# A change to a kernel

A Trainium2 kernel in raw Bass. Each change is traced through the code before it is run; then its result is given, and at the end why.

## The inputs

From the reference program:

~~~python
D_MODEL = 2048
BATCH = 1
SEQ = 256
DEPTH = 2
MIX = D_MODEL
HALF = MIX // 2
HEAD_DIM = 128
N_HEADS = HALF // HEAD_DIM
POOL_WINDOWS = (2, 4, 8, 16)
POOL_GROUPS = len(POOL_WINDOWS)
POOL_GW = HALF // POOL_GROUPS
MOBA_BLOCK = 256
MOBA_TOPK = 3
MOBA_Q_CHUNK = 64
DSA_TOPK_MAX = 256
DSA_IDX_HEADS = 8
DSA_IDX_DIM = 64
DSA_Q_CHUNK = 128
CONV_WIDTH = 31
N_EVEN = (DEPTH + 1) // 2
N_ODD = DEPTH // 2
EVEN_WIDTHS = (HALF, HALF, HALF, HALF, MIX)
EVEN_IN = 4 * HALF + MIX
ODD_WIDTHS = (HALF, HALF, HALF, DSA_IDX_HEADS * DSA_IDX_DIM, DSA_IDX_HEADS, DSA_IDX_DIM, HALF, HALF, MIX)
ODD_IN = 5 * HALF + DSA_IDX_HEADS * DSA_IDX_DIM + DSA_IDX_HEADS + DSA_IDX_DIM + MIX
EPS = 1e-6
NEG_INF = -1e30
kernel_name = 'hybrid_pool_moba_dsa_conformer_trunk'
_drawn_inputs = setup_inputs
def setup_inputs(seed: int = 0) -> dict:
    key = jax.random.key(seed)
    ks = jax.random.split(key, 18)
    f32 = jnp.float32
    def nrm(k, shape, s):
        return jax.random.normal(k, shape, f32) * s
    return {
        'x': nrm(ks[0], (BATCH, SEQ, D_MODEL), 1.0),
        'c': nrm(ks[1], (BATCH, D_MODEL), 1.0),
        'norm_g': 1.0 + nrm(ks[2], (DEPTH, D_MODEL), 0.02),
        'ada_w': nrm(ks[3], (DEPTH, D_MODEL, 3 * D_MODEL), 0.5 * D_MODEL ** -0.5),
        'ada_b': nrm(ks[4], (DEPTH, 3 * D_MODEL), 0.02),
        'w_out': nrm(ks[5], (DEPTH, MIX, D_MODEL), MIX ** -0.5),
        'ev_w_in': nrm(ks[6], (N_EVEN, D_MODEL, EVEN_IN), D_MODEL ** -0.5),
        'pool_w': nrm(ks[7], (N_EVEN, POOL_GROUPS, POOL_GW, POOL_GW), POOL_GW ** -0.5),
        'pool_scale': 1.0 + nrm(ks[8], (N_EVEN, HALF), 0.1),
        'moba_qn': 1.0 + nrm(ks[9], (N_EVEN, HEAD_DIM), 0.02),
        'moba_kn': 1.0 + nrm(ks[10], (N_EVEN, HEAD_DIM), 0.02),
        'od_w_in': nrm(ks[11], (N_ODD, D_MODEL, ODD_IN), D_MODEL ** -0.5),
        'dsa_qn': 1.0 + nrm(ks[12], (N_ODD, HEAD_DIM), 0.02),
        'dsa_kn': 1.0 + nrm(ks[13], (N_ODD, HEAD_DIM), 0.02),
        'conv_w': nrm(ks[14], (N_ODD, CONV_WIDTH, HALF), CONV_WIDTH ** -0.5),
        'conv_b': nrm(ks[15], (N_ODD, HALF), 0.02),
        'conv_ln_g': 1.0 + nrm(ks[16], (N_ODD, HALF), 0.02),
        'conv_ln_b': nrm(ks[17], (N_ODD, HALF), 0.02),
    }
def setup_inputs(seed=0):
    import zlib
    import numpy as np
    out = dict(_drawn_inputs(seed))
    spreads = {}
    factors = {'norm_g': 5.089,
     'ada_b': 2.986,
     'pool_scale': 3.602,
     'moba_qn': 8.0,
     'moba_kn': 8.0,
     'dsa_qn': 8.0,
     'dsa_kn': 8.0,
     'conv_b': 8.0,
     'conv_ln_g': 8.0,
     'conv_ln_b': 8.0}
    for name, (base, spread) in spreads.items():
        noise = np.random.default_rng([zlib.crc32(name.encode()), seed]).standard_normal(out[name].shape)
        drawn = base * np.exp(spread * noise) if base else spread * noise
        out[name] = __import__('jax').numpy.asarray(drawn.astype(out[name].dtype))
    for name, factor in factors.items():
        out[name] = (out[name] * factor).astype(out[name].dtype)
    return out
~~~

## The kernel

This version passes the check below. Parts that the changes do not touch are left out, as marked.

~~~python
from contextlib import ExitStack
import concourse.bass as bass
from concourse import mybir
F32 = mybir.dt.float32
F32R = mybir.dt.float32r
ALU = mybir.AluOpType
ACT = mybir.ActivationFunctionType
AX_X = mybir.AxisListType.X
P = 128
D_MODEL = 2048
SEQ = 256
HALF = D_MODEL // 2
KC = D_MODEL // P
HC = HALF // P
QT = SEQ // P
# ... lines 16 to 24 left out
U0, Q0, V0, G0, O0 = 0, 8, 24, 32, 48
AB1, QI1, KW1, Q1, V1, G1, O1 = 64, 80, 84, 85, 101, 109, 125
N_SLABS = 141
AHEAD = 2
K0, K1 = Q0 + 8, Q1 + 8
# ... lines 30 to 32 left out
FIRST = 4 * UNITS
# ... lines 34 to 39 left out
WIDE = (12, 8)
UNSPLIT = WIDE[0]
# ... lines 42 to 60 left out
def conv_plan():
    ops = [(2 * m + s, k) for m in range(HC // 2) for k in range(CONV_WIDTH) for s in range(2)]
    plan, n = {}, 0
    for w0, w1, taps in ((72, 86, 7), (86, 94, 8), (94, 98, 3), (98, 101, 8), (101, 102, 4), (102, 104, 7),
                         (104, 106, 4), (106, 110, 6)):
        for w in range(w0, w1):
            plan[w] = ops[n:n + taps]
            assert all(w > max(AB1 + 2 * j + 1, AB1 + WIDE[1] - 1) for j, _ in plan[w])
# ... lines 69 to 71 left out
def build(nc, xT, params, pool_w, w_slabs, ada_units, x1_dram, outT):
    ctx = ExitStack()
    with ctx:
        def sb(name, shape, dt=F32):
            return ctx.enter_context(nc.sbuf_tensor(name, shape, dt))
        def sem(name):
            return ctx.enter_context(nc.semaphore(name))
# ... lines 79 to 87 left out
        X = sb("X", [P, KC, SEQ])
        V = sb("V", [P, QT, HALF])
        Y = sb("Y", [P, HC, SEQ])
        U = sb("U", [P, HC, PAD + SEQ])
        T = sb("T", [P, 2, SEQ])
        SG = sb("SG", [P, 2, SEQ])
        SP = sb("SP", [P, 2, KEYS])
        PTs = sb("PTs", [P, 2, KEYS])
        KD = sb("KD", [P, QT, P])
# ... lines 97 to 100 left out
        ones = sb("ones", [P, P])
# ... lines 102 to 110 left out
        st = sb("st", [P, 5, 2 * KC])
        rr = sb("rr", [P, 2 * KC])
        nm = sb("nm", [P, 2, QT])
        ls = sb("ls", [P, 2, QT])
        rl = sb("rl", [P, 2, QT])
        m8 = sb("m8", [P, QT, 8])
        wi = sb("wi", [P, QT, IDX_HEADS])
        lnh = sb("lnh", [P, 2 * HC])
# ... lines 119 to 124 stand in the diff
        VX = V[:].rearrange("p a (b t) -> p (a b) t", t=SEQ)
        KT = X[:, HC:2 * HC, :].rearrange("p a t -> p (a t)").rearrange("p (q n) -> p q n", q=QT)
        PW = V[:].rearrange("p a (b c) -> p (a b) c", c=512).rearrange("p g (k n) -> p g k n", k=2)
        poolA, poolB = (t[:].rearrange("p a b -> p (a b)")[:, 0:2 * (SEQ + 16)].rearrange("p (c t) -> p c t", c=2)
                        for t in (SP, PTs))
        par_in, x_in, pw_in = sem("par_in"), sem("x_in"), sem("pw_in")
        raw_in = [sem(f"raw_in{i}") for i in range(4)]
        y_in = [sem(f"y_in{i}") for i in range(2)]
# ... lines 133 to 136 left out
        z_free = [sem(f"z_free{i}") for i in range(2)]
# ... lines 138 to 150 left out
        root_done = sem("root_done")
        diag_ready = sem("diag_ready")
        spread = sem("spread")
        rr_ready = sem("rr_ready")
        r_copied = sem("r_copied")
        q_read = sem("q_read")
        s_read = sem("s_read")
        xr_done = sem("xr_done")
# ... lines 159 to 165 stand in the diff
        gain_ready = sem("gain_ready")
        xr_in = [sem(f"xr_in{i}") for i in range(4)]
        store = [sem(f"store{i}") for i in range(4)]
        last_store = sem("last_store")
        d_ready, pool_mm, pool_out = sem("d_ready"), sem("pool_mm"), sem("pool_out")
        kdiag, kb_done, kmul = sem("kdiag"), sem("kb_done"), sem("kmul")
        ds_ready, scored, s_added, max_done = sem("ds_ready"), sem("scored"), sem("s_added"), sem("max_done")
        exp_done, p_scaled, pt_done, pt_copied = sem("exp_done"), sem("p_scaled"), sem("pt_done"), sem("pt_copied")
# ... lines 174 to 183 left out
        def run(eng, w0, w1, step):
            with eng.Fori(0, (w1 - w0) // 2) as t:
                step(w0, t)
                step(w0 + 1, t)
            if (w1 - w0) % 2:
                step(w1 - 1, None)
        def now(w, t):
            return w if t is None else w + 2 * t
        def unit_slot(n):
            return n % 8 if n < FIRST else n % 4
        def unit_uses(n, t):
            uses = n // 8 + 1 if n < FIRST else FIRST // 8 + (n - FIRST) // 4 + 1
            return uses if t is None else uses + t
# ... lines 197 to 208 left out
        def x_written(eng, layer, count):
            last = (O0, O1)[layer] + count - 1
            for w in (last - 1, last):
                eng.wait_ge(z_free[w % 2], w // 2 + 2)
# ... lines 213 to 216 left out
        def bank_uses(w, t):
            return w // 2 if t is None else w // 2 + t
# ... lines 219 to 225 left out
        def load_slab(eng, w, t):
            for half in range(2):
# ... lines 228 to 231 left out
                elif w > UNSPLIT:
                    eng.wait_ge(lo_done, 2 * now(w, t) + half + 1)
# ... lines 234 to 237 left out
                k0 = K0 if w < V0 else K1
                if k0 <= w < k0 + HC:
                    second = (w - k0) % 2
                    k = 8 * second + 4 * half
                    eng.dma_start(raw[:, slot].rearrange("p (a k) n -> p a (k n)", a=2),
                                  w_slabs[bass.ds(now(w - second, t), 2), :, k:k + 4, :]
                                  .rearrange("a p k n -> p a (k n)")).then_inc(raw_in[slot], 16)
                    continue
                eng.dma_start(raw[:, slot], w_slabs[bass.ds(now(w, t), 1), :, 8 * half:8 * half + 8, :]
                              .rearrange("a p k n -> p (a k) n")).then_inc(raw_in[slot], 16)
        @block.sync
        def _(sp):
# ... lines 250 to 252 left out
            def load_units(n, count, t):
                for u in range(count):
# ... lines 255 to 259 left out
                    sp.dma_start(unit_at(n + u), ada_units[bass.ds(unit, 1)].rearrange("a p n -> p (a n)"))\
# ... lines 261 to 282 left out
            def step(w, t):
                load_slab(sp, w + AHEAD, t)
                load_units(*units_at(w), t)
            for w0, w1 in ((13, 14), (14, 22), (22, 34), (34, 48), (48, 62), (62, 72),
                           (72, 91), (91, 99), (99, 110), (110, 125), (125, 131),
                           (131, 132), (132, N_SLABS - AHEAD)):
                if w0 in (13, 34, 62, 110, 131):
                    for w in range(w0, w1):
                        step(w, None)
                else:
                    run(sp, w0, w1, step)
            for j in range(KC - 4, KC):
                w = O1 + j
                sp.wait_ge(z_free[w % 2], w // 2 + 2)
# ... lines 297 to 299 left out
        def _(pool):
            n = [0]
            def own(ins):
                n[0] += 1
                ins.then_inc(pool_self, 1)
                pool.wait_ge(pool_self, n[0])
# ... lines 306 to 308 left out
            pool.memset(ones[:], 1.0).then_inc(const, 1)
            own(pool.memset(ident[:], 0.0))
            pool.affine_select(out=ident[:], in_=ident[:], compare_op=ALU.not_equal, fill=1.0, base=0,
                               pattern=[[-1, P]], channel_multiplier=1).then_inc(const, 1)
            pool.memset(U[:, :, 0:PAD], 0.0).then_inc(const, 1)
            pool.iota(rc[:], pattern=[[1, 16]], base=1, channel_multiplier=0,
                      allow_small_or_imprecise_dtypes=True).then_inc(const, 1)
            for c0, c1, q0 in ((0, P, 0), (P, KEYS, P)):
                own(pool.iota(D[:, c0:c1], pattern=[[1, c1 - c0]], base=-q0, channel_multiplier=-1,
                              allow_small_or_imprecise_dtypes=True))
                own(pool.affine_select(out=D[:, c0:c1], in_=D[:, c0:c1], compare_op=ALU.is_ge, fill=-BIG,
                                       base=q0, pattern=[[-1, c1 - c0]], channel_multiplier=1))
# ... lines 321 to 326 stand in the diff
                    a = HC * layer + h
                    if a >= 2:
                        pool.wait_ge(s_added, a - 1)
                    pool.tensor_scalar(DS[:, a % 2, :], mask[:], 2.0 ** -(h + 1), None, ALU.mult)\
                        .then_inc(ds_ready, 1)
            def load_x(layer, m):
                src = xT if layer == 0 else x1_dram
                if m >= 2:
                    pool.wait_ge(pv_done, HC * (layer + 1))
# ... lines 336 to 342 left out
                pool.dma_start(out, src[:, 4 * m:4 * m + 4, :]).then_inc(xr_in[m], 16)
            def add_square(j):
                pool.wait_ge(sq_done, KC + j + 1)
                if j == 0:
                    own(pool.tensor_copy(squares, T[:, 0, :]))
                else:
                    own(pool.tensor_tensor(squares, squares, T[:, j % 2, :], ALU.add))
                pool.sem_inc(stat_done, 1)
            def store_x(layer, m):
                x_written(pool, layer, 4 * (m + 1))
                pool.dma_start((x1_dram if layer == 0 else outT)[:, 4 * m:4 * m + 4, :],
                               X[:, 4 * m:4 * m + 4, :]).then_inc(store[m], 16)
            clear(2)
            clear(3)
# ... lines 357 to 362 stand in the diff
            slopes(0, range(0, 2))
            clear(7)
            slopes(0, range(2, HC))
            load_x(0, 2)
            load_x(0, 3)
            own(pool.memset(PTs[:, 0, :], 0.0))
            for c0, c1, q0 in ((0, P, 0), (P, KEYS, P)):
                pool.affine_select(out=PTs[:, 0, c0:c1], in_=PTs[:, 0, c0:c1], compare_op=ALU.is_ge,
                                   fill=NEG_INF, base=q0, pattern=[[-1, c1 - c0]],
# ... lines 372 to 375 left out
            add_square(1)
            clear(9)
            for m in range(3):
                for j in range(4 * m + 2, 4 * m + 6):
                    add_square(j)
                store_x(0, m)
            clear(10)
            store_x(0, 3)
# ... lines 384 to 389 stand in the diff
                pool.wait_ge(store[m], 16)
            load_x(1, 2)
            load_x(1, 3)
            load_x(1, 0)
            load_x(1, 1)
            for m in range(3):
                store_x(1, m)
            for m in range(3):
                pool.wait_ge(store[m], 32)
        @block.scalar
        def _(act):
# ... lines 401 to 403 left out
            def own(ins):
                n[0] += 1
                ins.then_inc(act_seq, 1)
                act.wait_ge(act_seq, n[0])
            def hi(w, t, halves=(0, 1)):
                for half in halves:
# ... lines 410 to 415 left out
                    if w >= UNSPLIT + 2:
                        act.wait_ge(pe_half, 2 * now(w, t) + half + 1)
                    act.activation(whi[:, slot], raw[:, slot], ACT.Copy).then_inc(hi_done, 1)
            def product(w, t):
                act.wait_ge(pe_half, 2 * now(w, t) + 2 + 4)
# ... lines 421 to 423 left out
            def square_x(i, j):
                if i >= 2:
                    act.wait_ge(stat_done, i - 1)
                act.activation(T[:, i % 2, :], X[:, j, :], ACT.Square).then_inc(sq_done, 1)
# ... lines 428 to 438 left out
                    act.wait_ge(xr_done, KC * layer + j + 1)
                    act.activation(hhi[:, j, :], X[:, j, :], ACT.Identity, bias=mod[:, col:col + 1])\
                        .then_inc(hhi_done, 1)
            def step_qk(w, t, q0, kind, layer):
                hi(w + AHEAD, t)
                evict_qk(w, t, q0, kind, layer)
            def evict_qk(w, t, q0, kind, layer):
                product(w, t)
# ... lines 447 to 452 stand in the diff
                if (w - k0) % 2:
                    product(w, None)
                    bank = Z[(k0 + pair) % 2]
                    act.activation(KT[:, :, 2 * P * pair:2 * P * (pair + 1)],
                                   bank[:].rearrange("p (a b) -> p a b", a=QT), ACT.Copy)
                    if pair:
                        b = (k0 + pair - 1) % 2
                        act.wait_ge(z_free[b], (k0 + 1 - b) // 2 + 1 + 2 * ((pair - 1) // 2 + 1))
                    for n in range(4):
                        q, h = n // 2, 2 * pair + n % 2
                        ins = act.activation(SG[:, q, n % 2 * P:(n % 2 + 1) * P], bank[:, n * P:(n + 1) * P],
                                             ACT.Square, accum_out=ksum[:, q, h:h + 1])
                    ins.then_inc(z_free[(k0 + pair) % 2], 2)
            def evict_v(w, v0, layer):
                pair = (w - v0) // 2
                if (w - v0) % 2:
                    product(w, None)
                    act.activation(V[:, :, 2 * P * pair:2 * P * (pair + 1)],
                                   Z[(v0 + pair) % 2][:].rearrange("p (a b) -> p a b", a=QT), ACT.Copy)\
                       .then_inc(z_free[(v0 + pair) % 2], 2)
            def tanh_gate(w, t, g0, layer):
                product(w, t)
                i = KC * layer + now(w, t) - g0
                if t is not None or i >= 2:
                    act.wait_ge(gated, i - 1)
                act.activation(T[:, w % 2, :], Z[w % 2][:, 0:SEQ], ACT.Tanh, scale=0.5).then_inc(tanh_done, 1)
            def round_gated(w, t, g0, layer):
                c = now(w, t) - g0
                act.wait_ge(gated, KC * layer + c + 1)
                act.activation(ghi[:, bass.ds(c, 1), :].rearrange("p a t -> p (a t)"), SG[:, w % 2, :],
# ... lines 483 to 487 left out
            def attend(layer, i):
                if 0 <= i + 2 < HC:
# ... lines 490 to 494 left out
                    for q in range(QT):
# ... lines 496 to 509 left out
                if 0 <= i < HC:
                    a = HC * layer + i
                    act.wait_ge(max_done, a + 1)
                    for q, (c0, c1) in enumerate(((0, P), (P, KEYS))):
# ... lines 514 to 526 left out
            for l in range(2):
                own(act.activation(qgain[:, l:l + 1], par[:, C_QK + 2 * l:C_QK + 2 * l + 1], ACT.Copy,
# ... lines 529 to 536 left out
            root(0, QT)
# ... lines 538 to 549 left out
            act.wait_ge(pe_half, 2 * WIDE[0] + 4)
            act.wait_ge(hlo_done, KC)
            for s in range(8):
                read = act.activation(U[:, s, PAD:PAD + SEQ], wide(s), ACT.Copy)
                if s < 4:
                    read.then_inc(z_free[s // 2], 3)
                else:
                    read.then_inc(s_read, 1)
                if s == 1:
                    hi(13, None)
            for i in range(4):
# ... lines 561 to 567 stand in the diff
            pool_evict(0)
            step_qk(15, None, Q0, "q", 0)
            for w in range(K0, V0):
                hi(w + AHEAD, None)
                evict_k(w, K0)
                if w < K0 + 2:
                    pool_evict(w - K0 + 1)
            for w in range(V0, G0 + 5):
                hi(w + AHEAD, None)
# ... lines 577 to 588 left out
            def square_new(j, t):
                w = O0 + j
                act.wait_ge(z_free[w % 2], bank_uses(w, t) + 2)
                act.wait_ge(stat_done, KC + now(j, t) - 1)
                act.activation(T[:, j % 2, :], flat(X[:, bass.ds(now(j, t), 1), :]), ACT.Square)\
# ... lines 594 to 607 left out
            root(2, QT)
# ... lines 609 to 618 left out
            def step_ab(w, t):
# ... lines 620 to 622 left out
                if w % 2 == 0:
                    if t is not None or pair > 0:
                        act.wait_ge(u_done, pair if t is None else pair + t)
                    act.activation(T[:, 0, :], Z[0][:, 0:SEQ], ACT.Copy, scale=0.5).then_inc(z_free[0], 1)
                else:
                    act.activation(T[:, 1, :], Z[1][:, 0:SEQ], ACT.Tanh, scale=0.5).then_inc(z_free[1], 1)
# ... lines 629 to 631 left out
            act.wait_ge(pe_half, 2 * (AB1 + WIDE[1]) + 4)
            for pair in range(4):
                half_a, tanh_b = (T, SG)[pair % 2][:, 0, :], (T, SG)[pair % 2][:, 1, :]
                if pair >= 2:
                    act.wait_ge(u_done, pair - 1)
                for out, s, func in ((half_a, 2 * pair, ACT.Copy), (tanh_b, 2 * pair + 1, ACT.Tanh)):
                    read = act.activation(out, wide(s), func, scale=0.5)
                    if pair < 2:
                        read.then_inc(z_free[pair], 2)
# ... lines 641 to 646 left out
            def step_qi(w, t):
                hi(w + AHEAD, t)
                product(w, t)
                act.activation(QI[:, bass.ds(now(w, t) - QI1, 1), :].rearrange("p a t -> p (a t)"),
                               Z[w % 2][:, 0:SEQ], ACT.Copy).then_inc(z_free[w % 2], 1)
# ... lines 652 to 654 left out
            act.activation(KW[:], Z[KW1 % 2][:, 0:SEQ], ACT.Copy).then_inc(z_free[KW1 % 2], 1)
            step_qk(85, None, Q1, "q", 1)
            for w in range(86, 94):
                if w < K1:
                    step_qk(w, None, Q1, "q", 1)
                else:
                    hi(w + AHEAD, None)
                    evict_k(w, K1)
# ... lines 663 to 668 left out
            for w in range(94, V1):
                hi(w + AHEAD, None)
                evict_k(w, K1)
# ... lines 672 to 679 left out
            for w in range(V1, 117):
                if w == 114:
                    root(4, QT)
# ... lines 683 to 705 left out
        def _(pe):
            for b in range(2):
                pe.sem_inc(z_free[b], 1)
            mm = nc.tensor.matmul
            def keep_warm(count, bank=PT):
                for _ in range(count):
                    mm(bank[:, 0:P], ones[:], ident[:], start=True, stop=True)
            def slab(w, t, ahi, alo, gated_last=None, between=None):
                out = Z[w % 2][:, 0:SEQ]
                pe.wait_ge(z_free[w % 2], bank_uses(w, t) + 1)
                for half in range(2):
                    s = half_slot(w, half)
                    pe.wait_ge(lo_done, 2 * now(w, t) + half + 1 + 4)
                    for k in range(8):
# ... lines 720 to 722 left out
                        mm(out, whi[:, s, k, :], ahi[:, c, :], start=(c == 0), stop=False)
                        mm(out, whi[:, s, k, :], alo[:, c, :], start=False, stop=False)
                        last = mm(out, wlo[:, s, k, :], ahi[:, c, :], start=False, stop=(c == KC - 1))
# ... lines 726 to 728 left out
            def slab_both(w, t, gated_last=None, between=None):
                out = Z[w % 2]
                pe.wait_ge(z_free[w % 2], bank_uses(w, t) + 1)
                for half in range(2):
                    s = half_slot(w, half)
                    pe.wait_ge(lo_done, 2 * now(w, t) + half + 1 + 4)
                    for k in range(8):
# ... lines 736 to 738 left out
                        if c:
                            mm(out[:, 0:SEQ], wlo[:, s, k, :], ghi[:, c, :], start=False, stop=False,
                               skip_group_check=True)
                        last = mm(out[:], whi[:, s, k, :], flat(both_g[:, c]), start=(c == 0), stop=(c == KC - 1),
                                  skip_group_check=True)
                        if c == 0:
                            mm(out[:, 0:SEQ], wlo[:, s, k, :], ghi[:, c, :], start=False, stop=False,
# ... lines 746 to 749 left out
            def wide_chunk(layer, w0, c):
                count = WIDE[layer]
                pe.wait_ge(hhi_done, KC * layer + c + 1)
                for s in range(count):
# ... lines 754 to 757 left out
                    mm(wide(s), whi[:, slot, k, :], hhi[:, c, :], start=(c == 0 and s % 2 == 0), stop=False,
                       skip_group_check=True)
                    mm(wide(s), wlo[:, slot, k, :], hhi[:, c, :], start=False, stop=False, skip_group_check=True)
                pe.wait_ge(hlo_done, KC * layer + c + 1)
                for s in range(count):
                    half, k = (count * c + s) // 8, (count * c + s) % 8
                    last = mm(wide(s), whi[:, half_slot(w0, half), k, :], hlo[:, c, :], start=False,
# ... lines 765 to 767 left out
            def unsplit_chunk(c):
                pe.wait_ge(h_done, c + 1)
                for s in range(WIDE[0]):
                    half, k = (WIDE[0] * c + s) // 8, (WIDE[0] * c + s) % 8
# ... lines 772 to 774 left out
                    last = mm(wide(s), raw[:, slot, k, :], X[:, c, :], start=(c == 0 and s % 2 == 0), stop=(c == KC - 1),
# ... lines 776 to 778 left out
            def slab_h(w, t):
                slab(w, t, hhi, hlo)
            def slab_g(w, t):
                slab(w, t, ghi, glo)
            def by_token(bank, chunk, first, last):
                for q in range(QT):
                    ins = mm(bank[:, q:q + 1], chunk[:, q * P:(q + 1) * P], ones[:, 0:1],
                             start=(first and q == 0), stop=last, skip_group_check=True)
                return ins
            def x_stat(i, runtime=None):
                pe.wait_ge(sq_done, (i if runtime is None else runtime) + 1)
                by_token(M, T[:, i % 2, :], i % KC == 0, i % KC == KC - 1).then_inc(stat_done, 1)
            def spread_token(i):
                pe.wait_ge(diag_ready, i + 1)
                for q in range(QT):
                    ins = mm(XB[:, q * P:(q + 1) * P], ones[:], KD[:, q, :], start=True, stop=True)
                ins.then_inc(spread, 1)
            def reduce_part(p, j, half=False):
# ... lines 797 to 799 left out
                        pe.wait_ge(mod_done, p)
                    if p >= 6:
                        pe.wait_ge(o_copied, HC if p < 10 else 2 * HC)
                ins = mm(O[:, j:j + 1], acc[:, p % 2, j * P:(j + 1) * P], ones[:, 0:1], start=True, stop=True)
                if j == HC - 1:
                    ins.then_inc(mod_sum, 1)
                return ins
            def reduce_piece(p):
                for j in range(HC):
# ... lines 809 to 820 stand in the diff
                pe.wait_ge(d_ready, g + 1)
                if g:
                    pe.wait_ge(pool_out, 2 * g)
                for o in range(2):
                    for k in range(2):
                        ins = mm(PT[:, o * SEQ:(o + 1) * SEQ], PW[:, g, k, o * P:(o + 1) * P],
                                 Y[:, 2 * g + k, :], start=(k == 0), stop=(k == 1))
                ins.then_inc(pool_mm, 1)
            def slab_v(w, v0, keys=False):
# ... lines 830 to 832 left out
                if not second:
                    pe.wait_ge(z_free[b], (v0 + 1 - b) // 2 + 1 + 2 * (pair // 2))
                for half in range(2):
                    s = half_slot(w, half)
                    pe.wait_ge(lo_done, 2 * w + half + 1 + 4)
                    for k in range(4):
# ... lines 839 to 843 left out
                        for q in range(QT):
# ... lines 845 to 847 left out
                            mm(out, hhi[:, c, tokens], upper, start=(c == 0 and q == 0), stop=False,
                               skip_group_check=True)
                            mm(out, hlo[:, c, tokens], upper, start=False, stop=False, skip_group_check=True)
                            last = mm(out, hhi[:, c, tokens], lower, start=False, stop=(c == KC - 1),
                                      skip_group_check=True)
                    last.then_inc(pe_half, 1)
            def attend(layer, v0, w):
                i = w - v0 - 3
                if 0 <= i + 1 < HC:
# ... lines 857 to 860 left out
                    for q in range(QT):
                        ins = nc.tensor.transpose(M[:, q * P:(q + 1) * P], KD[:, q, :], ident[:])
                    ins.then_inc(kb_done, 1)
                if 0 <= i < HC:
# ... lines 865 to 871 left out
                    mm(S[a % 2][:, 0:P], X[:, i, 0:P], keys[:, 0, :], start=True, stop=True)
                    mm(S[a % 2][:, P:KEYS].rearrange("p (a n) -> p a n", a=2), X[:, i, P:SEQ], keys,
# ... lines 874 to 885 left out
                if 0 <= i - 2 < HC:
# ... lines 887 to 889 left out
                    pe.wait_ge(z_free[b], (v0 + 1 - b) // 2 + 1 + 2 * (h // 4 + 1))
# ... lines 891 to 893 left out
                    mm(O[:, 0:SEQ], V[:, 0, h * P:(h + 1) * P], PTs[:, a % 2, 0:SEQ], start=True, stop=False)
                    mm(O[:, P:SEQ], V[:, 1, h * P:(h + 1) * P], PTs[:, a % 2, SEQ:KEYS],
                       start=False, stop=True).then_inc(pv_done, 1)
            def logits(hh):
                c, p0 = hh // 2, IDX_DIM * (hh % 2)
                keys = KW if p0 == 0 else KI
                if hh == 0:
                    pe.wait_ge(z_free[KW1 % 2], KW1 // 2 + 2)
# ... lines 902 to 906 left out
                mm(S[hh % 2][:, 0:P], QI[p0:p0 + IDX_DIM, c, 0:P], keys[p0:p0 + IDX_DIM, 0:P],
                   start=True, stop=True)
                mm(S[hh % 2][:, P:KEYS], QI[p0:p0 + IDX_DIM, c, P:SEQ], keys[p0:p0 + IDX_DIM, :],
# ... lines 910 to 922 left out
            for c in range(12):
                p = c // GROUP
                if c % GROUP == 0 and p not in halved:
# ... lines 926 to 928 left out
                    keep_warm(6, M)
                if c % GROUP == GROUP - 1 and p + 1 in halved:
                    reduce_half(p + 1, 0)
                if c % GROUP == 1 and p in halved:
                    reduce_half(p, 1)
                unsplit_chunk(c)
            unsplit_chunk(12)
            unsplit_chunk(13)
            pe.wait_ge(ada_done, UNITS * 4 + 4)
            for j in range(4, HC):
                reduce_part(3, j)
# ... lines 940 to 966 stand in the diff
                    reduce_piece(4)
            for w in range(V0, G0 + 5):
                if w == V0 + 4:
                    reduce_piece(5)
                if w < G0:
                    slab_v(w, V0)
                else:
                    slab_h(w, None)
# ... lines 975 to 977 left out
            run(pe, 37, 42, slab_h)
            slab(42, None, hhi, hlo, between=with_piece(6))
            run(pe, 43, O0, slab_h)
# ... lines 981 to 986 left out
            by_token(M, squares, True, False)
# ... lines 988 to 998 left out
                if c == 2 * GROUP:
                    reduce_piece(9)
                wide_chunk(1, AB1, c)
            run(pe, AB1 + WIDE[1], KW1, slab_h)
            slab_h(KW1, None)
            slab_h(85, None)
            pe.wait_ge(z_free[KW1 % 2], KW1 // 2 + 2)
            for q in range(QT):
# ... lines 1007 to 1018 stand in the diff
                    slab_v(w, V1)
                elif w == 113:
                    pe.wait_ge(ln_sq, 1)
                    slab(w, None, hhi, hlo, between=lambda c: c < HC and
                         by_token(XB, U[:, c, 0:SEQ], c == 0, c == HC - 1))
                    pe.sem_inc(var_mm, 1)
                else:
                    slab_h(w, None)
                attend(1, V1, w)
                if w == 110:
                    pe.wait_ge(conv_seq, N_TAPS)
                    for j in range(HC):
                        ins = mm(XB[:, 0:SEQ], ones[:], Y[:, j, :], start=(j == 0), stop=(j == HC - 1))
# ... lines 1032 to 1034 left out
            run(pe, 117, 124, slab_h)
# ... lines 1036 to 1042 left out
        def _(dve):
# ... lines 1044 to 1049 left out
            def lo(w, t, halves=(0, 1)):
                for half in halves:
                    s = half_slot(w, half)
                    dve.wait_ge(hi_done, 2 * now(w, t) + half + 1)
# ... lines 1054 to 1056 left out
            def add_units(first, count, t):
                for u in range(count):
# ... lines 1059 to 1063 left out
                    dve.scalar_tensor_tensor(acc[:, p % 2, :], unit_at(first + u), cact[:, bass.ds(k, 1)],
                                             acc[:, p % 2, :], ALU.mult, ALU.add).then_inc(ada_done, 1)
# ... lines 1066 to 1071 left out
            def half_units(first, count):
                for unit in range(first, first + count):
# ... lines 1074 to 1078 left out
                    seq(dve.scalar_tensor_tensor(out, unit_at(unit)[:, 0:half], cact[:, k:k + 1], out,
                                                 ALU.mult, ALU.add))
                    settle()
                    dve.scalar_tensor_tensor(out, unit_at(unit)[:, half:], cact[:, k + 1:k + 2], out,
                                             ALU.mult, ALU.add).then_inc(ada_done, 1)
            def keep_cols(p, c0, c1):
                return dve.tensor_tensor(mod[:, p * HC + c0:p * HC + c1], O[:, c0:c1],
                                         par[:, C_ADAB + p * HC + c0:C_ADAB + p * HC + c1], ALU.add)
# ... lines 1087 to 1089 left out
            def gain_cols(layer, g, h0, h1):
                p, j = H_PIECE[layer][g], GROUP * g + 2 * h0
                col = C_NORM + KC * layer + j
                scales = mod[:, p * HC + 4 * h0:p * HC + 4 * h1].rearrange("p (h c) -> p h c", c=4)[:, :, 0:2]
                out, gain = (a.rearrange("p (h c) -> p h c", c=2) for a in (
                    hgain[:, j:j + 2 * (h1 - h0)], par[:, col:col + 2 * (h1 - h0)]))
                return dve.scalar_tensor_tensor(out, scales, 1.0, gain, ALU.add, ALU.mult)
            def make_gain(layer, g, h0=0):
                dve.wait_ge(mod_done, H_PIECE[layer][g] + 1)
                gain_cols(layer, g, h0, 2).then_inc(gain_ready, 1)
            def rsqrt(i, cols, src, count, keys=None):
                a, s, r, y = (st[:, k, 0:cols] for k in (0, 1, 2, 3))
# ... lines 1102 to 1108 stand in the diff
                dve.wait_ge(root_done, i + 1)
                seq(dve.reciprocal(r, s))
                settle()
                seq(dve.tensor_tensor(y, r, r, ALU.mult))
                settle()
                seq(dve.scalar_tensor_tensor(st[:, 4, 0:cols], y, -0.5, a, ALU.mult, ALU.mult))
                settle()
                seq(dve.scalar_tensor_tensor(rr[:, 0:cols], st[:, 4, 0:cols], 1.5, r, ALU.add, ALU.mult))
                settle()
            def token_diag():
                for q in range(QT):
# ... lines 1120 to 1129 left out
            def lower_h(layer, j):
# ... lines 1131 to 1137 left out
                dve.scalar_tensor_tensor(hlo[:, j, :], X[:, j, :], mod[:, col:col + 1],
                                         hhi[:, j, :].bitcast(F32), ALU.add, ALU.subtract).then_inc(hlo_done, 1)
# ... lines 1140 to 1145 left out
            def gate(w, t, g0, layer):
                i = KC * layer + now(w, t) - g0
                half, j = (w - g0) // HC, now(w, t) - g0 - HC * ((w - g0) // HC)
                src = (Y, X)[half] if layer == 0 else (X, Y)[half]
                factor = 0.25 if (layer == 1 and half == 1) else 0.5
                dve.wait_ge(tanh_done, i + 1)
                dve.scalar_tensor_tensor(SG[:, w % 2, :], T[:, w % 2, :], 1.0, Z[w % 2][:, 0:SEQ],
                                         ALU.add, ALU.mult).then_inc(z_free[w % 2], 1)
                if src is X and t is None:
                    dve.wait_ge(o_copied, i + 1 - HC * (1 + layer) if layer == 0 else HC + (w - g0) + 1)
                dve.wait_ge(z_free[w % 2], bank_uses(w, t) + 2)
                dve.scalar_tensor_tensor(SG[:, w % 2, :], flat(src[:, bass.ds(j, 1), :]), factor,
                                         SG[:, w % 2, :], ALU.mult, ALU.mult).then_inc(gated, 1)
            def split_gated(w, t, g0, layer):
                c = now(w, t) - g0
                dve.wait_ge(ghi_done, KC * layer + c + 1)
                dve.tensor_tensor(flat(glo[:, bass.ds(c, 1), :]), SG[:, w % 2, :],
                                  flat(ghi[:, bass.ds(c, 1), :]).bitcast(F32), ALU.subtract)\
                    .then_inc(glo_done, 1)
            def add_x(w, t, o0, layer):
                j = now(w, t) - o0
                second, seg = (w - o0) // HC, (w - o0) % HC
                dve.wait_ge(pe_half, 2 * now(w, t) + 2 + 4)
                gcol = GATE[layer] * HC
                seg = seg if t is None else seg + 2 * t
                x = VX[:, bass.ds(seg, 1), :] if second else U[:, bass.ds(seg, 1), PAD:PAD + SEQ]
                out, factor = flat(X[:, bass.ds(j, 1), :]), mod[:, bass.ds(gcol + j, 1)]
                if layer == 1:
                    seq(dve.scalar_tensor_tensor(out, Z[w % 2][:, 0:SEQ], factor, flat(x), ALU.mult, ALU.add))
                    settle()
                    dve.scalar_tensor_tensor(out, Z[w % 2][:, SEQ:2 * SEQ], factor, out,
                                             ALU.mult, ALU.add).then_inc(z_free[w % 2], 1)
                    return
                dve.scalar_tensor_tensor(out, Z[w % 2][:, 0:SEQ], factor, flat(x),
                                         ALU.mult, ALU.add).then_inc(z_free[w % 2], 1)
            def pool_branch(g):
                win = 2 ** (g + 1)
                u = U[:, 2 * g:2 * g + 2, PAD - 16:PAD + SEQ]
                src, s, bufs = u, 1, (poolA, poolB)
                for lev in range(g + 1):
                    dst = bufs[lev % 2]
                    seq(dve.tensor_tensor(dst[:, :, s:SEQ + 16] if lev == 0 else dst[:, :, 2 * s - 1:SEQ + 16],
                                          src[:, :, s:SEQ + 16] if lev == 0 else src[:, :, 2 * s - 1:SEQ + 16],
                                          src[:, :, 0:SEQ + 16 - s] if lev == 0 else
                                          src[:, :, s - 1:SEQ + 16 - s], ALU.add))
                    settle()
                    src, s = dst, 2 * s
                d = Y[:, 2 * g:2 * g + 2, :]
                seq(dve.scalar_tensor_tensor(d, src[:, :, 16:], 1.0 / win, u[:, :, 16:], ALU.mult, ALU.subtract))
                settle()
                for c in range(2):
                    seq(dve.tensor_tensor(src[:, c, 16:16 + win], src[:, c, 16:16 + win], rc[:, 0:win], ALU.mult))
                settle()
                for c in range(2):
                    ins = dve.tensor_tensor(d[:, c, 0:win], src[:, c, 16:16 + win], u[:, c, 16:16 + win],
# ... lines 1201 to 1205 left out
            def attend(layer, i):
                if 0 <= i + 1 < HC:
                    a = HC * layer + i + 1
                    dve.wait_ge(kb_done, a + 1)
                    dve.tensor_scalar(KT[:, :, (i + 1) * P:(i + 2) * P],
                                      M[:, 0:SEQ].rearrange("p (q n) -> p q n", q=QT),
                                      par[:, C_QK + 2 * layer + 1:C_QK + 2 * layer + 2], None,
                                      ALU.mult).then_inc(kmul, 1)
                if 0 <= i < HC:
# ... lines 1215 to 1219 left out
                    for q, (c0, c1) in enumerate(((0, P), (P, KEYS))):
                        ins = dve.scalar_tensor_tensor(SP[:, a % 2, c0:c1], S[a % 2][:, c0:c1],
                                                       rr[:, KC * q + i:KC * q + i + 1], DS[:, a % 2, c0:c1],
                                                       ALU.mult, ALU.add)
# ... lines 1224 to 1227 left out
                if 0 <= i < HC:
                    settle()
                    dve.wait_ge(s_added, a0(layer, i) + 1)
                    for q, (c0, c1) in enumerate(((0, P), (P, KEYS))):
# ... lines 1232 to 1239 left out
            def divide(layer, i):
                if 0 <= i < HC:
# ... lines 1242 to 1245 left out
                    for q, (c0, c1) in enumerate(((0, P), (P, KEYS))):
# ... lines 1247 to 1251 left out
            def conv(w):
                for j, k in plan.get(w, ()):
                    wcol = C_CW + j * CONV_WIDTH + k
                    if k == 0:
                        dve.wait_ge(u_done, max(4, j + 1))
                        ins = dve.tensor_scalar(Y[:, j, :], U[:, j, 0:SEQ], par[:, wcol:wcol + 1],
                                                par[:, C_CB + j:C_CB + j + 1], ALU.mult, ALU.add)
                    else:
                        dve.wait_ge(conv_seq, taps[0] - 1)
                        ins = dve.scalar_tensor_tensor(Y[:, j, :], U[:, j, k:k + SEQ], par[:, wcol:wcol + 1],
                                                       Y[:, j, :], ALU.mult, ALU.add)
# ... lines 1263 to 1265 left out
            seq(dve.tensor_scalar(ctmp[:], ctmp[:], 1.0, None, ALU.add))
# ... lines 1267 to 1294 left out
            rsqrt(0, QT, M[:, 0:QT], D_MODEL)
# ... lines 1296 to 1329 left out
            dve.wait_ge(z_free[0], WIDE[0] // 2 + 1)
            pool_branch(0)
            plain(13, None)
            dve.wait_ge(z_free[1], WIDE[0] // 2 + 1)
# ... lines 1334 to 1338 left out
            plain(17, None)
            pool_branch(3)
            dve.wait_ge(acc_zero, 6)
            run(dve, 18, 20, plain)
            run(dve, 20, 22, plain)
            keep_piece(4)
            run(dve, 22, V0, plain)
            def attention_step(w, v0, g0, layer, more=None):
                i = w - v0 - 3
# ... lines 1348 to 1357 stand in the diff
                lo(w + AHEAD, None, (1,))
                if w > g0:
                    split_gated(w - 1, None, g0, layer)
                if w >= g0:
                    gate(w, None, g0, layer)
            for w in range(V0, G0 + 5):
                if w == V0 + 5:
                    keep_piece(5)
                attention_step(w, V0, G0, 0)
            def step_g(g0, layer):
                def step(w, t):
                    plain(w, t)
                    split_gated(w - 1, t, g0, layer)
                    gate(w, t, g0, layer)
                return step
# ... lines 1373 to 1376 left out
            def step_o(o0, layer):
                def step(w, t):
                    last = w + AHEAD >= N_SLABS
                    if not last:
                        lo(w + AHEAD, t, (0,))
                    units(w, t)
                    add_x(w, t, o0, layer)
                    if not last:
                        lo(w + AHEAD, t, (1,))
                return step
# ... lines 1387 to 1410 left out
            rsqrt(2, QT, M[:, 0:QT], D_MODEL)
# ... lines 1412 to 1435 left out
            def conv_silu(w):
                for j in range(2 * (w - 116), 2 * (w - 115)):
                    dve.wait_ge(ln_act, j + 1)
                    dve.scalar_tensor_tensor(Y[:, j, :], U[:, j, 0:SEQ], 1.0, Y[:, j, :],
                                             ALU.add, ALU.mult).then_inc(ln_out, 1)
# ... lines 1441 to 1443 left out
            for pair in range(4):
                half_a, tanh_b = (T, SG)[pair % 2][:, 0, :], (T, SG)[pair % 2][:, 1, :]
                if pair < 2:
                    dve.wait_ge(z_free[pair], (AB1 + WIDE[1]) // 2 + 1)
                else:
                    dve.wait_ge(s_read, 4 + 2 * (pair - 1))
                dve.scalar_tensor_tensor(U[:, pair, PAD:PAD + SEQ], tanh_b, 1.0, half_a,
                                         ALU.add, ALU.mult).then_inc(u_done, 1)
# ... lines 1452 to 1457 left out
            for w in range(AB1 + WIDE[1], 117):
                if w == 111:
                    dve.wait_ge(mean_mm, 1)
                    for j in range(HC):
                        seq(dve.scalar_tensor_tensor(Y[:, j, :], XB[:, 0:SEQ], -1.0 / HALF, Y[:, j, :],
                                                     ALU.mult, ALU.add))
                    settle()
                    dve.sem_inc(ln_sub, 1)
                if w == 114:
                    dve.wait_ge(var_mm, 1)
                    rsqrt(4, QT, XB[:, 0:QT], HALF)
# ... lines 1469 to 1476 left out
                if w < QI1 and w % 2:
                    j = (w - AB1) // 2
                    dve.wait_ge(z_free[1], w // 2 + 2)
                    dve.wait_ge(z_free[0], w // 2 + 2)
                    dve.scalar_tensor_tensor(U[:, j, PAD:PAD + SEQ], T[:, 1, :], 1.0, T[:, 0, :],
                                             ALU.add, ALU.mult).then_inc(u_done, 1)
                conv(w)
                if w == 85:
                    dve.wait_ge(wt_done, 1)
                    seq(dve.tensor_scalar(wi[:], XB[:, 0:SEQ].rearrange("p (a b) -> p a b", a=QT)
# ... lines 1487 to 1489 left out
                if 86 <= w < 94:
# ... lines 1491 to 1496 left out
                    for q, (c0, c1) in enumerate(((0, P), (P, KEYS))):
                        dve.scalar_tensor_tensor(PTs[:, 0, c0:c1], SP[:, hh % 2, c0:c1], wi[:, q, hh:hh + 1],
                                                 PTs[:, 0, c0:c1], ALU.mult, ALU.add).then_inc(score, 1)
                if 94 <= w < 98:
                    if w == 94:
                        dve.wait_ge(score, 2 * IDX_HEADS)
                    for r in range(2):
                        for q, (c0, c1) in enumerate(((0, P), (P, KEYS))):
                            seq(dve.max(m8[:, q, :], PTs[:, r, c0:c1]))
                        settle()
                        for q, (c0, c1) in enumerate(((0, P), (P, KEYS))):
                            seq(dve.match_replace(PTs[:, 1 - r, c0:c1], m8[:, q, :], PTs[:, r, c0:c1], -3e38))
                        settle()
                if w == 98:
                    seq(dve.tensor_scalar(MK[:], PTs[:, 0, :], -2e38, -BIG, ALU.is_ge, ALU.mult))
                    settle()
                    dve.tensor_tensor(MK[:], MK[:], D[:], ALU.add).then_inc(mask_ready, 1)
# ... lines 1514 to 1538 left out
def kernel(**inputs):
# ... lines 1540 to 1545 left out
    def cols(v):
        return v.reshape(-1, P).T
# ... lines 1548 to 1564 left out
    w_slabs = np.concatenate([wide(w_slabs[:WIDE[0]]), w_slabs[WIDE[0]:V0], by_token(w_slabs[V0:G0]), w_slabs[G0:AB1],
                              wide(w_slabs[AB1:AB1 + WIDE[1]]), w_slabs[AB1 + WIDE[1]:V1], by_token(w_slabs[V1:G1]),
                              w_slabs[G1:]])
    def piece(a, kind, layer, n):
        if kind == "gate":
            return a[layer][..., 2 * D_MODEL + PIECE * n:2 * D_MODEL + PIECE * (n + 1)]
        parts = []
        for at in (GROUP * P * n, GROUP * P * n + 2 * P):
            parts += [a[layer][..., D_MODEL + at:D_MODEL + at + 2 * P], a[layer][..., at:at + 2 * P]]
        return np.concatenate(parts, axis=-1)
# ... lines 1575 to 1585 left out
    arrays = {
        "xT": inputs["x"][0].T.reshape(KC, P, SEQ).transpose(1, 0, 2),
# ... lines 1588 to 1600 left out
    return np.ascontiguousarray(outT.transpose(1, 0, 2).reshape(D_MODEL, SEQ).T)[None]
~~~

## The check

Each version is built for the chip and then run in the instruction-level simulator with its race detector on. The run must end, and the outputs must be finite and agree with the reference within bounds. A version can fail by a data race, a semaphore race, a deadlock, NaN or inf, wrong values, a read of memory that it has not written, or a refusal by the build. The simulator fills memory that was never written with NaN and refuses most reads of bytes that still belong to an earlier tile.

## Change 1, to the kernel above

~~~diff
--- before.py
+++ after.py
@@ -119,6 +119,7 @@
         qgain = sb("qgain", [P, 2])
         ksum = sb("ksum", [P, QT, HC])
         rc = sb("rc", [P, 16])
+        qsum = sb("qsum", [P, 2, QT, HC])
         psum = [ctx.enter_context(nc.psum_tensor(f"bank{i}", [P, 512], F32)) for i in range(8)]
         Z, S, PT, O, M, XB = psum[0:2], psum[2:4], psum[4], psum[5], psum[6], psum[7]
         squares = SP[:, 0, 0:SEQ]
@@ -159,7 +160,7 @@
         h_done = sem("h_done")
         hhi_done = sem("hhi_done")
         hlo_done = sem("hlo_done")
-        qk_stat = sem("qk_stat")
+        q_sum = [sem(f"q_sum{i}") for i in range(4)]
         tanh_done = sem("tanh_done")
         gated = sem("gated")
         ghi_done, glo_done = sem("ghi_done"), sem("glo_done")
@@ -321,6 +322,10 @@
             def clear(piece):
                 pool.wait_ge(mod_sum, piece - 1)
                 pool.memset(acc[:, piece % 2, :], 0.0).then_inc(acc_zero, 1)
+            def q_stats(layer, h, squared, home):
+                own(pool.partition_all_reduce(squared, squared, P, bass.bass_isa.ReduceOp.add))
+                for q in range(QT):
+                    pool.dma_start(qsum[:, layer, q, h:h + 1], squared[0:1, q * P:(q + 1) * P]).then_inc(q_sum[home], 16)
             def slopes(layer, heads=range(HC)):
                 mask = D if layer == 0 else MK
                 for h in heads:
@@ -357,6 +362,12 @@
             clear(4)
             clear(5)
             pool.dma_start(PW, pool_w).then_inc(pw_in, 16)
+            for h in range(4):
+                pool.wait_ge(q_read, h + 1)
+                q_stats(0, h, (T, SG)[h // 2][:, h % 2, :], h)
+            for w in range(WIDE[0], K0):
+                pool.wait_ge(z_free[w % 2], w // 2 + 2)
+                q_stats(0, w - Q0, T[:, w % 2, :], w % 2)
             clear(6)
             load_x(0, 0)
             load_x(0, 1)
@@ -384,6 +395,9 @@
             clear(11)
             pool.wait_ge(z_free[KW1 % 2], KW1 // 2 + 2)
             pool.dma_start(KI[IDX_DIM:2 * IDX_DIM, :], KW[0:IDX_DIM, :]).then_inc(ki_in, 16)
+            for w in range(Q1, K1):
+                pool.wait_ge(z_free[w % 2], w // 2 + 2)
+                q_stats(1, w - Q1, T[:, w % 2, :], w % 2)
             pool.wait_ge(mask_ready, 1)
             slopes(1)
             for m in range(4):
@@ -447,6 +461,10 @@
                 gain = qgain[:, layer:layer + 1] if kind == "q" else 1.0
                 act.activation(X[:, bass.ds(now(w, t) - q0, 1), :].rearrange("p a t -> p (a t)"),
                                Z[w % 2][:, 0:SEQ], ACT.Copy, scale=gain)
+                h = w - q0
+                if layer == 0 or h >= 2:
+                    uses = (h - 2) // 2 if layer == 0 else 3 + h // 2
+                    act.wait_ge(q_sum[w % 2], 16 * QT * uses)
                 act.activation(T[:, w % 2, :], Z[w % 2][:, 0:SEQ], ACT.Square).then_inc(z_free[w % 2], 1)
             def evict_k(w, k0):
                 pair = (w - k0) // 2
@@ -561,7 +579,6 @@
                 act.activation(X[:, i, :], wide(8 + i), ACT.Copy, scale=qgain[:, 0:1])
                 act.activation((T, SG)[i // 2][:, i % 2, :], wide(8 + i), ACT.Square).then_inc(q_read, 1)
             hi(14, None)
-            act.wait_ge(qk_stat, 4)
             evict_qk(12, None, Q0, "q", 0)
             step_qk(13, None, Q0, "q", 0)
             step_qk(14, None, Q0, "q", 0)
@@ -809,12 +826,6 @@
                     reduce_part(p, j)
             def with_piece(p):
                 return lambda c: c < HC and reduce_part(p, c)
-            def qk_stats(w, t, q0):
-                pe.wait_ge(z_free[w % 2], bank_uses(w, t) + 2)
-                for q in range(QT):
-                    ins = mm(M[:, bass.ds(q * KC + now(w, t) - q0, 1)], T[:, w % 2, q * P:(q + 1) * P],
-                             ones[:, 0:1], start=True, stop=True)
-                ins.then_inc(qk_stat, 1)
             def pool_product(g):
                 if g == 0:
                     pe.wait_ge(pw_in, 16)
@@ -940,27 +951,13 @@
             keep_warm(6, M)
             unsplit_chunk(14)
             unsplit_chunk(15)
-            def slab_stat(q0):
-                def step(w, t):
-                    slab_h(w, t)
-                    qk_stats(w - 1, t, q0)
-                return step
             slab_h(12, None)
-            for i in range(4):
-                pe.wait_ge(q_read, i + 1)
-                for q in range(QT):
-                    ins = mm(M[:, q * KC + i:q * KC + i + 1], (T, SG)[i // 2][:, i % 2, q * P:(q + 1) * P],
-                             ones[:, 0:1], start=True, stop=True)
-                ins.then_inc(qk_stat, 1)
             slab_h(13, None)
-            qk_stats(12, None, Q0)
-            slab_stat(Q0)(14, None)
+            slab_h(14, None)
             pool_product(0)
-            slab_stat(Q0)(15, None)
+            slab_h(15, None)
             for w in range(K0, V0):
                 slab_v(w, K0, keys=True)
-                if w == K0:
-                    qk_stats(w - 1, None, Q0)
                 if w < K0 + 2:
                     pool_product(w - K0 + 1)
                 if w == 20:
@@ -1007,12 +1004,11 @@
                 ins = nc.tensor.transpose(XB[:, q * P:(q + 1) * P], KW[:, q * P:(q + 1) * P], ident[:])
             ins.then_inc(wt_done, 1)
             for w in range(86, K1):
-                slab_stat(Q1)(w, None)
+                slab_h(w, None)
                 logits(w - 86)
             for w in range(K1, V1):
                 slab_v(w, K1, keys=True)
                 if w == K1:
-                    qk_stats(w - 1, None, Q1)
                     logits(w - 86)
             for w in range(V1, 117):
                 if w < G1:
@@ -1102,7 +1098,7 @@
                 if keys is not None:
                     parts = a.rearrange("p (q n) -> p q n", q=QT)
                     seq(dve.tensor_scalar(parts[:, :, HC:KC], keys, 1.0 / count, EPS, ALU.mult, ALU.add))
-                    a, src = parts[:, :, 0:HC], src.rearrange("p (q n) -> p q n", q=QT)[:, :, 0:HC]
+                    a = parts[:, :, 0:HC]
                     settle()
                 dve.tensor_scalar(a, src, 1.0 / count, EPS, ALU.mult, ALU.add).then_inc(var_ready, 1)
                 a = st[:, 0, 0:cols]
@@ -1348,10 +1344,11 @@
                 lo(w + AHEAD, None, (0,))
                 divide(layer, i - 1)
                 if w == v0:
-                    dve.wait_ge(qk_stat, HC * (layer + 1))
+                    for home, uses in enumerate((3 + 4 * layer, 3 + 4 * layer, 1, 1)):
+                        dve.wait_ge(q_sum[home], 16 * QT * uses)
                     for b in range(2):
                         dve.wait_ge(z_free[b], (v0 + 1 - b) // 2 + 1)
-                    rsqrt(2 * layer + 1, 2 * KC, M[:, 0:2 * KC], P, ksum[:])
+                    rsqrt(2 * layer + 1, 2 * KC, qsum[:, layer, :, :], P, ksum[:])
                     dve.sem_inc(rr_ready, 1)
                 attend(layer, i)
                 units(w, None)
~~~

### Trace

1. The diff, hunk by hunk.
- `qsum` [P,2,2,8] fp32 is added: 128 bytes per partition.
- `qk_stat` goes and four semaphores `q_sum[0..3]` come.
- `q_stats` on Pool: all-reduce in place, then two DMAs into `qsum`, each +16 on `q_sum[home]`.
- Pool layer 0: heads 0–3 from T and SG with homes 0–3, then w=12..15 from T with home `w % 2`. These stand before `clear(6)`.
- Pool layer 1: w=85..92 before `mask_ready`.
- ACT `evict_qk`: a wait on `q_sum[w % 2]` before the Square.
- ACT: `act.wait_ge(qk_stat, 4)` removed.
- PE: `qk_stats`, `slab_stat` and the four-head loop removed, so bank M loses these writes.
- DVE `rsqrt`: `src` is no longer re-sliced; the caller passes `qsum[:, layer, :, :]` and waits on all four homes.

2. Do the values agree? The old product `T-chunk.T @ ones` summed the 128 dims of a head for each token. The all-reduce leaves that sum in every row. `squared[0:1, q*P:(q+1)*P]` holds 128 tokens, and `qsum[:, layer, q, h:h+1]` gives token q·128+p to partition p. Both sides have 128 fp32 elements. The shapes are [P,1] and [1,128]; the Trainium skill does not say that a builder refuses this. Only dim 0 steps partitions. In `rsqrt`, `a` is [P,2,8] from 32 columns split as q=2, n=16, and `src` is [P,2,8]. `layer` 0 and 1 both fit. The values match.

3. Is the all-reduce legal on its engine? T and SG are SBUF tensors and GpSimd does cross-partition work there. `own` adds a completion wait before the DMA is issued, which meets the GPSIMD page's warning that consecutive Pool instructions are no barrier. No PSUM is touched.

4. Do the counts on `q_sum` fit? One head adds 32.
- Layer 0, home 0: h=0, 4 (w=12), 6 (w=14), so 96. Home 1: h=1, 5, 7, so 96. Homes 2 and 3: 32 each.
- ACT: w=12 gives uses=(4-2)//2=1, wait 32; w=13 likewise on home 1; w=14 and w=15 give 2, wait 64.
- Layer 1: w=85 (h=0) is home 1, w=86 home 0. At w=87, h=2, uses=4: 3 from layer 0 plus w=85. At w=92, h=7, uses=6: 3 plus w=86, 88, 90. The final count is 7.
- DVE wants 3, 3, 1, 1, then 7, 7, 1, 1.
Each DMA pair on a home is issued only after ACT's wait for the previous pair, through Square and `z_free`, and each wait asks for the full sum. At w=85 and 86 there is no wait, but DVE's waits at w=24 cover layer 0. No ambiguous count appears.

5. Can the moved Pool work hang? Pool reaches the layer-0 waits after `clear(5)`, which needs `mod_sum` 4. `q_read` then comes from ACT, and `z_free[0] >= 8` for w=12 comes from ACT's eviction. ACT at w=12 needs q_sum[0]=32 from head 0, already supplied. `clear(6)` needs piece 4, reduced at w=20, later than w=15. DVE's `acc_zero` 6 at w=18 precedes any need for `clear(6)`. In layer 1, `clear(11)` needs ten pieces; `reduce_piece(9)` runs in the wide part before w=85, and `mask_ready` follows at w=98. No cycle appears in the printed lines.

6. Who rewrites T after Pool's reads? At w=12, T[:,0] is covered by q_sum[0]≥32; at w=14 by ≥64; w=13 and 15 likewise on home 1. The last uses, w=14 and 15, are covered by DVE's waits at w=24. ACT's tanh into T starts at w=32, after ACT has waited on `max_done` for earlier heads, which follows DVE's step at w=24. T is ordered.

7. Who rewrites SG? Heads 2 and 3 live in `(T, SG)[h // 2][:, h % 2, :]`, that is SG[:,0] and SG[:,1]. Their DMAs read `squared[0:1, ...]` of SG and report only on q_sum[2] and q_sum[3]. Formerly `act.wait_ge(qk_stat, 4)` held ACT until PE had read all four heads. That line is gone.

The next printed writer is `evict_k(17, K0)`: pair 0, `act.activation(SG[:, q, n % 2 * P:...], ..., ACT.Square, accum_out=...)`. It covers all 256 columns of both SG rows, row 0 of the partitions included. Its waits are `product(17)`, on `pe_half`; `if pair:` is false for pair 0.

8. Does some other path order it? Every line naming `q_sum` is new, so all of them stand in the diff: Pool's increments, ACT's wait on `q_sum[w % 2]` (homes 0 and 1 only), and DVE's waits at `w == v0`. DVE's are at w=24, after ACT's w=17. PE takes no q_sum wait, so `pe_half` for w=17 carries none. Pool itself never waits on q_sum.

What remains is inference from the queue. ACT at w=14 waits for q_sum[0]≥64, meaning head 4's DMAs finished, and these were issued after those of heads 2 and 3. That settles the in-place all-reduces of SG, since `own` waited for them. It does not wait for the completion of the DMA reads.

9. Does the Trainium skill's DMA page make the later DMA a substitute? It says that on one SDMA engine's queue a later completion implies that the earlier descriptor finished reading, and that SWDGE posts from all 16 engines. With equal shapes the chip would probably have read SG in time. The same page says nothing orders DMAs across the 16 engines, and gives the completion semaphore as the ordering a kernel has. By semaphores, the DMA reads of SG for heads 2 and 3 and ACT's Square at w=17 are unordered. A detector that follows semaphores reports that on any schedule; one that credits queue order would not.

10. DVE's remaining accesses: `qsum` is read after all four homes reach their counts, so it is never read unwritten. `ksum` keeps its `z_free` waits. M loses only its statistics users.

11. Weighing. Counts, values, T and progress close. One fault is met: an ordering lost with `qk_stat`, between the SG DMA reads (homes 2 and 3) and `evict_k` at w=17. The doubt is whether order on one software DMA queue is credited. The forecast is a data race on SG.

Verdict before the run: it fails with a data race (chance of passing: 36 in 100).

### Result

The version passed the check.

## Why change 1 passed

A near version failed with a semaphore race:

~~~text
SemaphoreRace: Activation (I-1468) waits for semaphore $146 q_sum >= 64, which can be met by Pool (I-1053) (incremented it to 16), Pool (I-1054) (incremented it to 32), Pool (I-1058) (incremented it to 48), Pool (I-1059) (incremented it to 64) and also by Pool (I-1058) (incremented it to 48), Pool (I-1059) (incremented it to 64), Pool (I-1063) (incremented it to 80), Pool (I-1064) (incremented it to 96): on hardware the wait may pass after either.
~~~

From that version to this one (the hunks that bear on the fault; one other is left out):

~~~diff
--- before.py
+++ after.py
@@ -323,8 +323,8 @@
                 pool.wait_ge(mod_sum, piece - 1)
                 pool.memset(acc[:, piece % 2, :], 0.0).then_inc(acc_zero, 1)
-            def q_stats(layer, h, squared):
+            def q_stats(layer, h, squared, home):
                 own(pool.partition_all_reduce(squared, squared, P, bass.bass_isa.ReduceOp.add))
                 for q in range(QT):
-                    pool.dma_start(qsum[:, layer, q, h:h + 1], squared[0:1, q * P:(q + 1) * P]).then_inc(q_sum, 16)
+                    pool.dma_start(qsum[:, layer, q, h:h + 1], squared[0:1, q * P:(q + 1) * P]).then_inc(q_sum[home], 16)
             def slopes(layer, heads=range(HC)):
                 mask = D if layer == 0 else MK
@@ -365,8 +365,8 @@
             for h in range(4):
                 pool.wait_ge(q_read, h + 1)
-                q_stats(0, h, (T, SG)[h // 2][:, h % 2, :])
+                q_stats(0, h, (T, SG)[h // 2][:, h % 2, :], h)
             for w in range(WIDE[0], K0):
                 pool.wait_ge(z_free[w % 2], w // 2 + 2)
-                q_stats(0, w - Q0, T[:, w % 2, :])
+                q_stats(0, w - Q0, T[:, w % 2, :], w % 2)
             clear(6)
             load_x(0, 0)
@@ -398,5 +398,5 @@
             for w in range(Q1, K1):
                 pool.wait_ge(z_free[w % 2], w // 2 + 2)
-                q_stats(1, w - Q1, T[:, w % 2, :])
+                q_stats(1, w - Q1, T[:, w % 2, :], w % 2)
             pool.wait_ge(mask_ready, 1)
             slopes(1)
@@ -463,7 +463,7 @@
                                Z[w % 2][:, 0:SEQ], ACT.Copy, scale=gain)
                 h = w - q0
-                if h >= (4 if layer == 0 else 2):
-                    done = h - 1 if layer or h > 5 else 2
-                    act.wait_ge(q_sum, 16 * QT * (HC * layer + done))
+                if layer == 0 or h >= 2:
+                    uses = (h - 2) // 2 if layer == 0 else 3 + h // 2
+                    act.wait_ge(q_sum[w % 2], 16 * QT * uses)
                 act.activation(T[:, w % 2, :], Z[w % 2][:, 0:SEQ], ACT.Square).then_inc(z_free[w % 2], 1)
             def evict_k(w, k0):
@@ -1345,5 +1345,6 @@
                 divide(layer, i - 1)
                 if w == v0:
-                    dve.wait_ge(q_sum, 16 * QT * HC * (layer + 1))
+                    for home, uses in enumerate((3 + 4 * layer, 3 + 4 * layer, 1, 1)):
+                        dve.wait_ge(q_sum[home], 16 * QT * uses)
                     for b in range(2):
                         dve.wait_ge(z_free[b], (v0 + 1 - b) // 2 + 1)
~~~

The weakest place is reuse of a square that Pool's DMAs still read. For T, each home has one head outstanding: head 4 is issued only after ACT's Square at w=12, which follows `act.wait_ge(q_sum[w % 2], 16 * QT * uses)` at 32. So 32, 64 and 96 on home 0 can only mean heads 0, 4 and 6.

The near version counted all heads on one `q_sum`. Its wait for 64 (h=4 or 5) was meant for two heads. The message lists I-1053/1054 with I-1058/1059, or I-1058/1059 with I-1063/1064; counted from zero at 32 a head, these are heads 0 and 1, or 1 and 2. In the second case head 0 need not be complete. The rule that a wait must not be met by different increments comes from the message.

For SG, homes 2 and 3 are waited for only by DVE, while `evict_k` at w=17 overwrites SG. ACT's wait of 64 at w=14 needs both DMAs of head 4, issued on the same Pool queue after those of heads 2 and 3. The DMA page says a later completion on one engine's queue means earlier descriptors have finished reading. Both sides have 128 elements, so by the page's rule k is 16 and every engine is covered. That the detector credits this is likely, not printed.

On a chip. No chip run of this version is shown, and a pass in the simulator leaves that open.

The trace in hindsight. Step 9 went wrong. It quoted the rule that a later completion proves earlier reads finished, then set it aside because "nothing orders DMAs across the 16 engines". That limit was let stand although the step itself noted that all 16 engines post and that the shapes are equal: every `q_stats` DMA moves [1,128] to [128,1], so by the page all 16 engines take part in each, and 64 on `q_sum[0]` needs all of them for head 4. The hazard is a write after a DMA read, which this rule covers.

Step 8 is false in saying the w=14 wait leaves the SG reads open. Its statement that `pe_half` for w=17 carries no q_sum wait is false too: PE's `slab_v` at w=16 waits for `z_free` at 9, which ACT's Square at w=14 (bank 0) raises only after its q_sum wait for 64. Step 9's "unordered" and step 11's finding fall with it. Step 9 did name the doubt about crediting queue order, but step 11 still chose the race. The counts in step 4 recount correctly, and the T argument in step 6 holds.

To carry over. When a removed semaphore guarded a buffer that DMAs read, check whether a later DMA of the same queue, on the same engines, is waited for in full before the overwrite: that proves the earlier reads done. For counts, keep DMAs that may finish in either order on separate semaphores, unless each wait asks for all of them, as with the two DMAs of one head here, or for none of them and they are ordered after that wait or after the increments it counts.
